# Hybrid layer: windowed pooling, gated recurrence and feed-forward with split weights

A Trainium2 kernel in raw Bass, and a series of changes to it. Each change is traced through the code, then its result is given.

Weight tiles are loaded by the sync queue into two slots of `raw`; the scalar engine writes a high part into `whi`, the vector engine writes the remainder into `wlo`, and each `unit` on the tensor engine accumulates three matmuls per `k` in a PSUM bank. The first two weight tiles arrive together in chunks and, with the next six, feed the pooling branch, and later loops run the recurrent heads, the output projection and the feed-forward blocks. In the pooling branch, `cache_tiles` transposes cached rows into bank `OT`, `cache_copy` moves them into `uu`, and `pool_means`, `pool_product`, `pool_hi` and `pool_lo` form the pooled product and its split. Nothing schedules this automatically: every order between engines is a counted semaphore wait, with `piece_used`, and from the third tile on `hi_ready` and `lo_ready`, counting two halves per weight tile.

## The inputs

The reference program's inputs, by name, type and shape:

~~~text
x_prompt: float32 [1, 256, 2048]
x_sample: float32 [8, 8, 2048]
cache_pool: float32 [1, 8, 15, 1024]
state_hgrn: float32 [1, 8, 8, 128, 128]
lb_param: float32 [2, 1024]
norm1: float32 [1, 2048]
w_in: float32 [1, 2048, 5120]
w_pool: float32 [1, 4, 256, 256]
pool_scale: float32 [1, 1024]
hg_norm: float32 [1, 1024]
w_o: float32 [1, 2048, 2048]
norm2: float32 [1, 2048]
w_gate: float32 [1, 2048, 5632]
w_up: float32 [1, 2048, 5632]
w_down: float32 [1, 5632, 2048]
norm_f: float32 [2048]
~~~

## The kernel

This version passes the check below. Parts that the changes do not touch are left out, as marked.

~~~python
from contextlib import ExitStack
import concourse.bass as bass
from concourse import mybir
F32 = mybir.dt.float32
F32R = mybir.dt.float32r
BF16 = mybir.dt.bfloat16
U32 = mybir.dt.uint32
ALU = mybir.AluOpType
ACT = mybir.ActivationFunctionType
MUL, ADD, SUB = ALU.mult, ALU.add, ALU.subtract
P = 128
D = 2048
KD = D // P
HD = D // 2
TP, NB, TS = 256, 8, 8
NS = NB * TS
HB, HS = NB // 2, NS // 2
N = TP + NS
CH = 128
NC = TP // CH
PW = 1024
WINDOWS = (2, 4, 8, 16)
NG = len(WINDOWS)
GC = PW // NG
CACHE = max(WINDOWS) - 1
HEADS = 8
FF = 5632
KF = FF // P
BLOCKS = 4
KB = KF // BLOCKS
EPS = 1e-6
LP, LS = 7, 3
PARAMS = (("norm1", KD), ("norm2", KD), ("norm_f", KD), ("lb_param", 2 * HEADS),
          ("pool_scale", PW // P), ("hg_norm", HEADS))
C_ID = 0
C_AI = C_ID + P
C_MP = C_AI + P
C_MS = C_MP + LP * P
C_BM = C_MS + LS * (NS // 2)
C_IC = C_BM + NB // 2
C_END = C_IC + NG * 16
# ... lines 42 to 44 left out
QSTEP = 32
F0 = O0 + KD
PER_BLOCK = 2 * KB + KD
PUTS = LP + LS + 2
# ... lines 49 to 67 left out
def hybrid_kernel(nc, cache_pool, state_hgrn, w_in, w_pool, w_o, w_gate, w_up, w_down,
                  consts, x_turned, w_first_two, w_first_pool, params,
                  y_turned, pool_prompt, hgrn_prompt, pool_sample, hgrn_sample):
    def by_rows(w):
        return w.rearrange("(k p) c -> p k c", p=P)
# ... lines 73 to 75 left out
    with ctx:
        def keep(name, shape, dt=F32):
            return ctx.enter_context(nc.sbuf_tensor(name, shape, dt))
        def region(stack, tensors):
            return [stack.enter_context(nc.sbuf_tensor(n, s, d)) for n, s, d in tensors]
        def passing(tensors):
            with ExitStack() as st:
                return region(st, tensors)
        def sem(name):
            return ctx.enter_context(nc.semaphore(name))
# ... lines 86 to 123 left out
        UW = CACHE + TP + NB * (CACHE + TS)
# ... lines 125 to 135 left out
        s1, s2, dg = region(late, [("s1", [P, P], F32), ("s2", [P, P], F32), ("dg", [P, N], F32)])
        late.close()
        early.close()
        bank = [ctx.enter_context(nc.psum_tensor(f"bank{i}", [P, 512], F32)) for i in range(8)]
        zb, (SA, SB, SC, TV, TK, OT) = bank[:2], bank[2:]
        ident = cst[:, C_ID:C_ID + P]
        def pcol(name, i):
            at = 0
            for n, r in PARAMS:
                if n == name:
                    return par[:, bass.ds(i + at, 1)]
                at += r
        CHUNKS = ((0, 2), (2, 4), (4, 6), (6, 8), (8, 10), (10, 12), (12, 14), (14, 16))
        BEHIND = (1, 3, 5, 7, 9, 11, 13)
        raw_loaded = [sem("raw_loaded0"), sem("raw_loaded1")]
        hi_ready, lo_ready, piece_used, unit_read = (sem(n) for n in ("hi_ready", "lo_ready", "piece_used", "unit_read"))
        ident_loaded, masks_loaded, par_loaded, wp_loaded, cache_loaded, s0_loaded = (
            sem(n) for n in ("ident_loaded", "masks_loaded", "par_loaded", "wp_loaded",
                             "cache_loaded", "s0_loaded"))
        x_loaded = [sem(f"x_loaded{chunk}") for chunk in range(len(CHUNKS))]
        w_first = [sem(f"w_first{chunk}") for chunk in range(len(CHUNKS))]
        w2_loaded = [sem("w2_loaded0"), sem("w2_loaded1")]
        first_hi, first_lo, w3_loaded = (sem(n) for n in ("first_hi", "first_lo", "w3_loaded"))
        fill_done, lb_max, lb_exp, lb_ready = (
            sem(n) for n in ("fill_done", "lb_max", "lb_exp", "lb_ready"))
        dve_link, newton_step = sem("dve_link"), sem("newton_step")
        xsq_act, xsq_dve, first_kept, rms_sum, rms_mean, rms_std, stat_mm = (
            sem(n) for n in ("xsq_act", "xsq_dve", "first_kept", "rms_sum", "rms_mean", "rms_std", "stat_mm"))
        ahi_ready, alo_ready = (sem(n) for n in ("ahi_ready", "alo_ready"))
        t_ones, tails_ready, sc_zero, acc_zero, pad_zero, cache_tr, cache_in, win_step, win_ready, fix_ready, pooled_ready = (
            sem(n) for n in ("t_ones", "tails_ready", "sc_zero", "acc_zero", "pad_zero", "cache_tr", "cache_in", "win_step", "win_ready", "fix_ready",
                             "pooled_ready"))
        pool_mm, mp_hi_s, mp_lo_s, st_tr, st_copied, out_done = (
            sem(n) for n in ("pool_mm", "mp_hi_s", "mp_lo_s", "st_tr", "st_copied", "out_done"))
        zf_tanh, f_ready, prod_ready, q_ready, qr_ready, qm_ready, kx_ready, km_ready = (
            sem(n) for n in ("zf_tanh", "f_ready", "prod_ready", "q_ready", "qr_ready", "qm_ready", "kx_ready",
                             "km_ready"))
        v_tr, k_tr, vt_ready, kt_ready, vm_ready, sc_mm, sc_put, put_go = (
            sem(n) for n in ("v_tr", "k_tr", "vt_ready", "kt_ready", "vm_ready", "sc_mm", "sc_put", "put_go"))
        v3_hi, v3_lo, k3_lo = (sem(n) for n in ("v3_hi", "v3_lo", "k3_lo"))
        st_mm, s1_ready, s2_ready, s2_stored, sdec_ready, sn_mm, sn_ready, sn_stored = (
            sem(n) for n in ("st_mm", "s1_ready", "s2_ready", "s2_stored", "sdec_ready", "sn_mm", "sn_ready", "sn_stored"))
        o_mm, o_squared, o_std, o_rec, o_scaled, o_back = (
            sem(n) for n in ("o_mm", "o_squared", "o_std", "o_rec", "o_scaled", "o_back"))
        g_act, gated, gm_hi, gm_lo, oss_fill, qm_zero = (
            sem(n) for n in ("g_act", "gated", "gm_hi", "gm_lo", "oss_fill", "qm_zero"))
        x1_sq, x1_acc, h2_hi, h2_lo = (sem(n) for n in ("x1_sq", "x1_acc", "h2_hi", "h2_lo"))
        ffn_mean, gate_act, hid_ready, hid_hi, hid_lo = (
            sem(n) for n in ("ffn_mean", "gate_act", "hid_ready", "hid_hi", "hid_lo"))
        yg_ready, x2_sq, x2_acc, last_sq, y_mean, y_scaled, y_diag, y_spread = (
            sem(n) for n in ("yg_ready", "x2_sq", "x2_acc", "last_sq", "y_mean", "y_scaled", "y_diag", "y_spread"))
        block = ctx.enter_context(nc.Block())
        def after(eng, semaphore, value):
            if not isinstance(value, int) or value > 0:
                eng.wait_ge(semaphore, value)
        HALF = ((0, 8), (8, 16))
        def first_raw(chunk):
            both = raw[:, :, :].rearrange("p s x -> p (s x)")[:, 2 * CHUNKS[chunk][0] * P:2 * CHUNKS[chunk][1] * P]
            return both.rearrange("p (k u c) -> p k u c", u=2, c=P)
        def side_by_side(w, chunk):
            return w[:, :, CHUNKS[chunk][0] * P:CHUNKS[chunk][1] * P].rearrange("p u (k c) -> p k u c", c=P)
        HALF_D = ((0, 8), (8, KB))
        Y_TOKENS = (0, P, N - P)
        Y_PIECES = ((0, 2), (2, 4), (4, 7), (7, 10), (10, 13), (13, 16))
        def blocks_of(ap, level, n):
            return ap[:, 0:n].rearrange("p (m a j) -> p m a j", a=2, j=2 ** level)
        def times(level, n, lo, t0=0):
            m, m0 = n // 2 ** (level + 1), t0 // 2 ** (level + 1)
            return tl[level][:, m0:m0 + m, lo:lo + 2].unsqueeze(3).to_broadcast([P, m, 2, 2 ** level])
        def prod_in(level, which):
            m = (N if level < LS else TP) // 2 ** (level + 1)
            return tl[level][:, 0:m, which:which + 1].rearrange("p (m a) q -> p m (a q)", a=2)
        def second_turned(ap):
            return ap[:, CH:TP][:, ::-1]
        def half_of(ap, level, a):
            return ap.rearrange("p (m a j) -> p m a j", a=2, j=2 ** level)[:, :, a, :]
        def spaced(ap):
            return ap.rearrange("p (g t) -> p g t", t=HS)[:, :, 0:2 * TS]
        def spaced_half(ap, level):
            return spaced(ap).rearrange("p g (m a j) -> p g m a j", a=2, j=2 ** level)[:, :, :, 1, :]
        def grouped(ap, level):
            return ap.rearrange("p (g m j) -> p g m j", g=NB // 2, j=2 ** level)
        def left_halves(ap, level):
            step = 2 ** (level + 1)
            return bass.AP(ap.tensor, ap.offset, [ap.ap[0], [CH + 2 ** level, NC], [step, CH // step], [1, 2 ** level]])
        def facing(ap, level, j):
            size = 2 ** (level + 1)
            return bass.AP(ap.tensor, ap.offset + HS * j + 2 ** level,
                           [ap.ap[0], [CH + HS * (CH // HS - 1 - 2 * j), NC], [size, HS // size], [1, 2 ** level]])
        def facing_out(ap, level, j):
            return bass.AP(ap.tensor, ap.offset + HS // 2 * j,
                           [ap.ap[0], [(CH + HS * (CH // HS - 1 - 2 * j)) // 2, NC], [2 ** level, HS // 2 ** (level + 1)],
                            [1, 2 ** level]])
        def right_half(ap, level):
            return ap.rearrange("p (m a j) -> p m a j", a=2, j=2 ** level)[:, :, 1, :]
        def kept(u):
            return xsq[:, 12 + u, :]
        def load_x(eng, chunk):
            k0, k1 = CHUNKS[chunk]
            eng.dma_start(x1[:, k0:k1, :], x_turned[:, k0:k1, :]).then_inc(x_loaded[chunk], 16)
        def store_turned(eng, first):
            for i in range(first, len(Y_PIECES), 2):
                a, b = Y_PIECES[i]
                eng.wait_ge(y_scaled, i + 1)
                eng.dma_start(y_turned[:, a:b, :], yg[:, a:b, :]).then_inc(out_done, 16)
        def first_weights(eng, chunk):
            k0, k1 = CHUNKS[chunk]
            eng.dma_start(raw[:, :, :].rearrange("p s x -> p (s x)").rearrange("p (k c) -> p k c", c=2 * P)[:, k0:k1, :],
                          w_first_two[:, k0:k1, :]).then_inc(w_first[chunk], 16)
        @block.sync
        def _(sp):
            def load(n, par_, view, tiles, col):
                after(sp, lo_ready, 2 * n - 6)
                k0, nk = tiles
                sp.dma_start(raw[:, par_, 0:nk * P].rearrange("p (k c) -> p k c", c=P),
                             view[:, bass.ds(k0, nk), bass.ds(col, P)]).then_inc(raw_loaded[par_], 16)
            for chunk in range(len(CHUNKS)):
                first_weights(sp, chunk)
                load_x(sp, chunk)
            def pool_tile(n, par_, tiles=(0, KD)):
                k0, k1 = tiles
                return sp.dma_start(raw[:, par_, k0 * P:k1 * P].rearrange("p (k c) -> p k c", c=P),
                                    w_first_pool[n - 2][:, k0:k1, :])
            sp.dma_start(cst[:, C_ID:C_ID + P], consts[:, C_ID:C_ID + P]).then_inc(ident_loaded, 16)
            sp.wait_ge(first_lo, 4)
            for p, tiles in enumerate(HALF):
                pool_tile(2, 0, tiles).then_inc(w2_loaded[p], 16)
            sp.wait_ge(first_lo, len(CHUNKS))
            pool_tile(3, 1).then_inc(w3_loaded, 16)
            sp.dma_start(cache_t[:, :], cache_pool[0].rearrange("b t c -> (b t) c")).then_inc(cache_loaded, 16)
            sp.dma_start(cst[:, C_AI:C_END], consts[:, C_AI:C_END]).then_inc(masks_loaded, 16)
            for n in range(U0 + 4, H0):
                sp.wait_ge(lo_ready, 2 * n - 6)
                pool_tile(n, n % 2).then_inc(raw_loaded[n % 2], 16)
                if n == U0 + 4:
                    sp.dma_start(wp[:, :, :, :], w_pool[0].rearrange("g (k p) d -> p g k d", p=P)).then_inc(wp_loaded, 16)
            sp.dma_start(pool_sample[0, :, 0:CACHE - TS, :], cache_pool[0, :, TS:CACHE, :]).then_inc(out_done, 16)
            with sp.Fori(0, HEADS) as h:
                for j, part in enumerate((2, 1, 3, 4)):
                    load(H0 + 4 * h + j, j % 2, win_v, (0, KD), part * PW + h * P)
            with sp.Fori(0, KD // 2) as i:
                for k in range(2):
                    load(O0 + 2 * i + k, k, wo_v, (0, KD), (2 * i + k) * P)
            with sp.Fori(0, BLOCKS) as b:
                with sp.Fori(0, KB) as j:
                    for k, view in enumerate((wg_v, wu_v)):
                        load(F0 + PER_BLOCK * b + 2 * j + k, k, view, (0, KD), (b * KB + j) * P)
                with sp.Fori(0, KD // 2) as j:
                    for k in range(2):
                        load(F0 + 2 * KB + PER_BLOCK * b + 2 * j + k, k, wd_v, (b * KB, KB), (2 * j + k) * P)
            store_turned(sp, 0)
            sp.wait_ge(s2_stored, 16 * HEADS)
            sp.wait_ge(sn_stored, 16 * HEADS)
            sp.wait_ge(out_done, 16 * (3 + len(Y_PIECES)))
        @block.tensor
        def _(pe):
            def unit(n, par_, rhs, halves=HALF, between=(None, None), tile_wait=None,
                     after_tile=None, own_bank=None, read=None):
                after(pe, unit_read, n - 1 if read is None else read)
                last_k = halves[1][1] - 1
                for p, (k0, k1) in enumerate(halves):
                    pe.wait_ge(hi_ready, 2 * n + p - 3)
                    pe.wait_ge(lo_ready, 2 * n + p - 3)
                    for k in range(k0, k1):
                        if tile_wait is not None:
                            tile_wait(k)
                        r_hi, r_lo = rhs(k)
                        cols = slice(k * P, (k + 1) * P)
                        out = (zb[par_] if own_bank is None else own_bank)[:, 0:N]
                        pe.matmul(out, whi[:, par_, cols], r_hi, start=(k == 0), stop=False)
                        pe.matmul(out, whi[:, par_, cols], r_lo, start=False, stop=False)
                        last = pe.matmul(out, wlo[:, par_, cols], r_hi, start=False, stop=(k == last_k))
                        if k == k1 - 1:
                            last.then_inc(piece_used, 1)
                        if after_tile is not None:
                            after_tile(k)
                    if between[p] is not None:
                        between[p]()
            def a_rhs(k):
                return a_hi[:, k, :], a_lo[:, k, :]
            def m_rhs(k):
                if k < HEADS:
                    return bp_hi[:, k, :], bp_lo[:, k, :]
                return bh_hi[:, k - HEADS, :], bh_lo[:, k - HEADS, :]
            def h_rhs(k):
                return h_hi[:, k, :], h_lo[:, k, :]
            def keep_busy(count):
                for _ in range(count):
                    pe.matmul(OT[:, :].rearrange("p (a b) -> p a b", b=P), ones[:, :],
                              ones[:, :].unsqueeze(1).to_broadcast([P, 4, P]), start=True, stop=True)
            pe.wait_ge(fill_done, 1)
            keep_busy(3)
            for k in range(KD):
                pe.wait_ge(ahi_ready, k + 1)
                pe.wait_ge(alo_ready, k + 1)
                cols = slice(k * P, (k + 1) * P)
                for chunk in range(len(CHUNKS)):
                    if k == CHUNKS[chunk][0]:
                        pe.wait_ge(first_hi, chunk + 1)
                        pe.wait_ge(first_lo, chunk + 1)
                for u in range(2):
                    out = zb[u][:, 0:N]
                    pe.matmul(out, whi[:, u, cols], a_hi[:, k, :], start=(k == 0), stop=False)
                    pe.matmul(out, whi[:, u, cols], a_lo[:, k, :], start=False, stop=False)
                    last = pe.matmul(out, wlo[:, u, cols], a_hi[:, k, :], start=False, stop=(k == KD - 1))
                    if u == 0 and k == HALF[0][1] - 1:
                        last.then_inc(piece_used, 1)
                    if k == KD - 1:
                        last.then_inc(piece_used, 1 + u)
            def rms_first():
                pe.wait_ge(fill_done, 3)
                pe.wait_ge(xsq_dve, 5)
                pe.matmul(TK[:, 0:N], ones[:, :], xsq[:, 0, :], start=True, stop=True).then_inc(rms_sum, 1)
            def cache_tiles(g):
                pe.wait_ge(ident_loaded, 16)
                pe.wait_ge(cache_loaded, 16)
                after(pe, cache_in, g)
                for c in range(2):
                    cols = slice((2 * g + c) * P, (2 * g + c + 1) * P)
                    last = pe.transpose(OT[:, c * P:c * P + NB * CACHE], cache_t[:, cols],
                                        ident[0:NB * CACHE, 0:NB * CACHE])
                last.then_inc(cache_tr, 1)
            def pool_states(g):
                pe.wait_ge(tails_ready, g + 1)
                after(pe, st_copied, g)
                for c in range(2):
                    last = pe.transpose(TK[0:NS + CACHE, c * P:(c + 1) * P], tails[:, c, :], ident)
                last.then_inc(st_tr, 1)
            def pool_product(g):
                pe.wait_ge(wp_loaded, 16)
                pe.wait_ge(pooled_ready, g + 1)
                for ct, bk in enumerate((SA, SB)):
                    if g >= 1:
                        pe.wait_ge(mp_lo_s, 2 * (g - 1) + ct + 1)
                    for kc in range(2):
                        last = pe.matmul(bk[:, 0:N], wp[:, g, kc, ct * P:(ct + 1) * P], pooled[:, kc, :],
                                         start=(kc == 0), stop=(kc == 1))
                    last.then_inc(pool_mm, 1)
            def spread_rms(k):
                if k == 9:
                    cache_tiles(0)
                    rms_first()
            def fourth_end():
                cache_tiles(2)
                pool_states(0)
            def fifth_end():
                pool_states(1)
                pool_product(0)
            def sixth_mid():
                cache_tiles(3)
            def sixth_end():
                pool_product(1)
                pool_states(2)
            pe.wait_ge(fill_done, 3)
            unit(U0 + 2, 0, a_rhs, own_bank=SC, read=0)
            unit(U0 + 3, 1, a_rhs, between=(None, lambda: cache_tiles(1)), after_tile=spread_rms, own_bank=TV, read=0)
            pe.wait_ge(first_kept, 1)
            unit(U0 + 4, 0, a_rhs, between=(None, fourth_end), read=0)
            pe.wait_ge(first_kept, 2)
            unit(U0 + 5, 1, a_rhs, between=(None, fifth_end), read=0)
            unit(U0 + 6, 0, a_rhs, between=(sixth_mid, sixth_end))
            unit(U0 + 7, 1, a_rhs, between=(None, lambda: pool_product(2)))
            def rec_scores(r, n):
                pe.wait_ge(kx_ready, (LP + 1) * (r + 1))
                after(pe, k3_lo, r)
                pe.transpose(TK[:, 0:P], kp[:, 0:CH], ident)
                pe.transpose(TK[:, P:TP], kp[:, CH:TP], ident)
# ... lines 403 to 423 left out
                for l in range(4, LP):
                    last = level(SC, (l - 4) * P, l)
                last.then_inc(sc_mm, 1)
                for c in range(NC):
# ... lines 428 to 482 left out
            def rec_back(r):
                pe.wait_ge(o_scaled, r + 1)
                pe.transpose(OT[:, 0:P], tm[:, 0, :], ident)
                pe.transpose(OT[:, P:TP], tm[:, 1, :], ident)
                pe.transpose(OT[:, TP:TP + P], tm[:, 2, :], ident).then_inc(o_back, 1)
# ... lines 488 to 490 left out
            def scored_late(n, par_, r):
                unit(n, par_, a_rhs, between=(None, lambda: rec_scores(r, n)))
            def state_and_out(n, par_, r):
                unit(n, par_, a_rhs, between=(lambda: rec_state(r), lambda: rec_out(r)))
            def turned_early(n, par_, r):
                unit(n, par_, a_rhs, between=(lambda: rec_back(r), None))
            scored_late(H0 + 3, 1, 0)
            with pe.Fori(0, HEADS - 1) as i:
# ... lines 499 to 501 left out
                scored_late(H0 + 4 * i + 7, 1, i + 1)
            def part_of(j, k0, k1, used=0):
                for k in range(k0, k1):
                    if k % 8 == 0:
# ... lines 506 to 535 left out
            def a2_tile(k):
                pe.wait_ge(h2_hi, k + 1)
                pe.wait_ge(h2_lo, k + 1)
            def rms_second():
                pe.wait_ge(x1_acc, KD)
                pe.matmul(TV[:, 0:N], ones[:, :], acc[:, :], start=True, stop=True).then_inc(stat_mm, 1)
            def ffn(b, first, final):
                n0 = F0 + PER_BLOCK * b
                if first:
                    unit(n0, 0, a_rhs, between=(rms_second, None), tile_wait=a2_tile)
                    unit(n0 + 1, 1, a_rhs)
                with pe.Fori(1 if first else 0, KB) as j:
# ... lines 548 to 550 left out
                def h_tile(k):
                    pe.wait_ge(hid_hi, KB * b + k + 1)
                    pe.wait_ge(hid_lo, KB * b + k + 1)
                unit(nd, 0, h_rhs, HALF_D, tile_wait=h_tile)
                unit(nd + 1, 1, h_rhs, HALF_D)
                with pe.Fori(1, KD // 2 - 1 if final else KD // 2) as j:
                    for k in range(2):
                        unit(nd + 2 * j + k, k, h_rhs, HALF_D)
                if final:
# ... lines 560 to 564 left out
                    def early_sum():
                        pe.wait_ge(x2_acc, KD - 1)
                        square_columns(acc, True)
                    unit(nd + KD - 2, 0, h_rhs, HALF_D)
                    unit(nd + KD - 1, 1, h_rhs, HALF_D, between=(None, early_sum))
                    pe.wait_ge(last_sq, 1)
                    square_columns(sq, False).then_inc(stat_mm, 1)
# ... lines 572 to 578 left out
        def _(act):
            def split_hi(n, par_, halves=HALF):
                act.wait_ge(raw_loaded[par_], 8 * (n - par_) - 16)
                for p, tiles in enumerate(halves):
                    hi_piece(n, par_, p, tiles)
            def hi_piece(n, par_, p, tiles):
                k0, k1 = tiles
                after(act, piece_used, 2 * n + p - 3)
                act.activation(whi[:, par_, k0 * P:k1 * P], raw[:, par_, k0 * P:k1 * P], ACT.Copy)\
                   .then_inc(hi_ready, 1)
            act.dma_start(par[:, :], params[:, :]).then_inc(par_loaded, 16)
            act.wait_ge(fill_done, 3)
            act.activation(warm[:, 0:1], epst[:, 0:1], ACT.Sqrt)
            def square(k0):
                act.activation(xsq[:, k0:k0 + 4, :], x1[:, k0:k0 + 4, :], ACT.Square).then_inc(xsq_act, 1)
            def first_piece(chunk):
                act.wait_ge(w_first[chunk], 16)
                act.activation(side_by_side(whi, chunk), first_raw(chunk), ACT.Copy).then_inc(first_hi, 1)
            def cache_copy(g):
                act.wait_ge(cache_tr, g + 1)
                after(act, pooled_ready, g - 1)
                act.wait_ge(pad_zero, 1)
                for c in range(2):
                    seqs = uu[:, g % 2, c, CACHE + TP:UW].rearrange("p (b t) -> p b t", b=NB)[:, :, 0:CACHE]
                    last = act.activation(seqs, OT[:, c * P:c * P + NB * CACHE].rearrange("p (b t) -> p b t", b=NB),
                                          ACT.Copy)
                last.then_inc(cache_in, 1)
            first_piece(0)
            act.wait_ge(par_loaded, 16)
            for k in range(KD):
                for chunk in range(len(CHUNKS)):
                    if k == CHUNKS[chunk][0]:
                        act.wait_ge(x_loaded[chunk], 16)
                act.activation(a_hi[:, k, :], x1[:, k, :], ACT.Copy, scale=pcol("norm1", k)).then_inc(ahi_ready, 1)
                if k in BEHIND:
                    first_piece(BEHIND.index(k) + 1)
            square(0)
            act.wait_ge(w2_loaded[0], 16)
            hi_piece(2, 0, 0, HALF[0])
            square(4)
            act.wait_ge(w2_loaded[1], 16)
            hi_piece(2, 0, 1, HALF[1])
            square(8)
            square(12)
            act.wait_ge(w3_loaded, 16)
            hi_piece(3, 1, 0, HALF[0])
            hi_piece(3, 1, 1, HALF[1])
            act.wait_ge(xsq_dve, 2)
            for u in range(2):
                act.wait_ge(piece_used, 2 * u + 2)
                act.activation(kept(u), zb[u][:, 0:N], ACT.Copy).then_inc(first_kept, 1)
            split_hi(U0 + 4, 0)
            cache_copy(0)
            act.wait_ge(rms_sum, 1)
            act.activation(xsq[:, 1, :], TK[:, 0:N], ACT.Sqrt, bias=epst[:, 0:1], scale=1.0 / D).then_inc(rms_std, 1)
            act.activation(xsq[:, 2, :], TK[:, 0:N], ACT.Identity, bias=epst[:, 0:1], scale=1.0 / D).then_inc(rms_mean, 1)
            def tail_copy(g):
                act.wait_ge(unit_read, U0 + 2 * g + 2)
                act.wait_ge(cache_in, g + 1)
                after(act, st_tr, g)
                for c in range(2):
                    row = uu[:, g % 2, c, :]
                    act.activation(tails[:, c, 0:NS].rearrange("p (b t) -> p b t", b=NB),
                                   row[:, CACHE + TP:UW].rearrange("p (b t) -> p b t", b=NB)[:, :, CACHE:CACHE + TS],
                                   ACT.Copy)
                    last = act.activation(tails[:, c, NS:], row[:, TP:TP + CACHE], ACT.Copy)
                last.then_inc(tails_ready, 1)
            def state_copy(g):
                act.wait_ge(st_tr, g + 1)
                act.activation(st_new[:, g * TP:(g + 1) * TP], TK[0:NS + CACHE, 0:TP], ACT.Copy).then_inc(st_copied, 1)
            def pool_hi(g):
                for ct, bk in enumerate((SA, SB)):
                    j = 2 * g + ct
                    act.wait_ge(pool_mm, j + 1)
                    act.activation(bp_hi[:, j, :], bk[:, 0:N], ACT.Copy, scale=pcol("pool_scale", j)).then_inc(mp_hi_s, 1)
            cache_copy(1)
            split_hi(U0 + 5, 1)
            tail_copy(0)
            act.wait_ge(lb_max, 1)
            act.activation(lbt[:, 1:3, :], lbt[:, 1:3, :], ACT.Exp).then_inc(lb_exp, 1)
            tail_copy(1)
            cache_copy(2)
            state_copy(0)
            split_hi(U0 + 6, 0)
            act.wait_ge(raw_loaded[1], 8 * (U0 + 6) - 16)
            hi_piece(U0 + 7, 1, 0, HALF[0])
            state_copy(1)
            pool_hi(0)
            hi_piece(U0 + 7, 1, 1, HALF[1])
            tail_copy(2)
            cache_copy(3)
            split_hi(U0 + 8, 0)
            pool_hi(1)
            state_copy(2)
            pool_hi(2)
            def forget(h, n):
                act.wait_ge(unit_read, n + 1)
                act.activation(zf[:, :], zf[:, :], ACT.Tanh, scale=0.5).then_inc(zf_tanh, 1)
                after(act, kx_ready, (LP + 1) * h)
                after(act, qr_ready, (LP + 1) * h)
                act.wait_ge(zf_tanh, h + 1)
                act.activation(tl[0][:, :, 1:3], zf[:, :].rearrange("p (m a) -> p m a", a=2), ACT.Identity,
                               bias=lbt[:, 3, bass.ds(h, 1)], scale=lbt[:, 5, bass.ds(h, 1)]).then_inc(f_ready, 1)
            def silu_q(h, n):
                act.wait_ge(unit_read, n + 1)
                act.activation(zq[:, :], zq[:, :], ACT.Silu).then_inc(q_ready, 1)
            def silu_g(g, n):
                act.wait_ge(unit_read, n + 1)
                after(act, gm_lo, g)
                act.activation(ga[:, :], zf[:, :], ACT.Silu).then_inc(g_act, 1)
# ... lines 689 to 715 left out
            def rec_scale(r):
                act.wait_ge(newton_step, 3 * (r + 2))
                for i in range(3):
                    last = act.activation(tm[:, i, :], OT[:, i * P:(i + 1) * P], ACT.Copy, scale=stat[:, 3 + i:4 + i])
                last.then_inc(o_scaled, 1)
# ... lines 721 to 728 left out
            def load_s0(h):
                act.wait_ge(o_mm, h)
                act.wait_ge(sdec_ready, h)
                act.dma_start(s0[:, :, :], state_hgrn[0, :, bass.ds(h, 1), :, :].rearrange("b o k v -> k (b o) v"))\
                   .then_inc(s0_loaded, 16)
# ... lines 734 to 740 left out
            def gate_split(h):
                act.wait_ge(gated, h + 1)
                act.activation(bh_hi[:, h, :], ga[:, :], ACT.Copy).then_inc(gm_hi, 1)
# ... lines 744 to 782 left out
            rec_squares(HEADS - 1, silu_next=False)
            act.wait_ge(raw_loaded[0], 8 * (O0 + 2) - 16)
            hi_piece(O0 + 2, 0, 0, HALF[0])
            rec_scale(HEADS - 1)
# ... lines 787 to 789 left out
            def h2_part(j):
                act.wait_ge(unit_read, O0 + j + 1)
                act.activation(a_hi[:, j, :], x1[:, j, :], ACT.Copy, scale=pcol("norm2", j)).then_inc(h2_hi, 1)
# ... lines 793 to 798 left out
            def silu(n):
                act.wait_ge(unit_read, n + 1)
                act.activation(sg[:, :], zg[:, :], ACT.Silu).then_inc(gate_act, 1)
            def hidden_hi(c, j):
                act.wait_ge(hid_ready, c + 1)
                act.activation(h_hi[:, j, :], hid[:, :], ACT.Copy).then_inc(hid_hi, 1)
            def ffn(b, first, final):
                n0 = F0 + PER_BLOCK * b
                def pair(j, halves):
                    split_hi(n0 + 2 * j + 1, 1)
                    silu(n0 + 2 * j)
                    split_hi(n0 + 2 * j + 2, 0, halves)
                    hidden_hi(KB * b + j, j)
# ... lines 812 to 824 left out
                def y_part(j):
                    act.wait_ge(unit_read, nd + j + 1)
                    act.activation(yg[:, j, :], x1[:, j, :], ACT.Copy, scale=pcol("norm_f", j)).then_inc(yg_ready, 1)
# ... lines 828 to 858 left out
        def _(dve):
            links = [0]
            def link(ins):
                links[0] += 1
                ins.then_inc(dve_link, 1)
                dve.wait_ge(dve_link, links[0])
            def split_lo(n, par_, halves=HALF):
                for p, tiles in enumerate(halves):
                    lo_piece(n, par_, p, tiles)
            def lo_piece(n, par_, p, tiles):
                dve.wait_ge(hi_ready, 2 * n + p - 3)
                cols = slice(tiles[0] * P, tiles[1] * P)
                dve.tensor_tensor(wlo[:, par_, cols], raw[:, par_, cols], whi[:, par_, cols].bitcast(F32), SUB)\
                   .then_inc(lo_ready, 1)
            def done(n):
                dve.wait_ge(piece_used, 2 * n + 2)
            def scaled(n, par_, out):
                done(n)
                return dve.tensor_tensor(out, zb[par_][:, 0:N], rbc[:, :], MUL)
# ... lines 878 to 883 left out
            def split_rest(out_lo, src, out_hi):
                return dve.tensor_tensor(out_lo, src, out_hi.bitcast(F32), SUB)
# ... lines 886 to 895 left out
            def lower_bound_max():
# ... lines 897 to 900 left out
                dve.tensor_tensor(lbt[:, 2, :], rows[:, 1, :], lbt[:, 0, :], SUB).then_inc(lb_max, 1)
            def lower_bound():
                dve.wait_ge(lb_exp, 1)
                link(dve.tensor_tensor(lbt[:, 3, :], lbt[:, 1, :], lbt[:, 2, :], ADD))
                link(dve.reciprocal(lbt[:, 0, :], lbt[:, 3, :]))
                link(dve.tensor_tensor(lbt[:, 4, :], lbt[:, 1, :], lbt[:, 0, :], MUL))
                dve.tensor_scalar(lbt[:, 5, :], lbt[:, 4, :], -0.5, 0.5, MUL, ADD)
                dve.tensor_scalar(lbt[:, 3, :], lbt[:, 4, :], 0.5, 0.5, MUL, ADD).then_inc(lb_ready, 1)
            def first_piece(chunk):
                dve.wait_ge(first_hi, chunk + 1)
                dve.tensor_tensor(side_by_side(wlo, chunk), first_raw(chunk),
                                  side_by_side(whi, chunk).bitcast(F32), SUB).then_inc(first_lo, 1)
            first_piece(0)
            for k in range(KD):
# ... lines 915 to 921 left out
            def fold(out, a, b, count):
                dve.tensor_tensor(out, a, b, ADD).then_inc(xsq_dve, 1)
                dve.wait_ge(xsq_dve, count)
# ... lines 925 to 936 left out
                def step(ins):
                    newtons[0] = newtons[0] + 1
                    ins.then_inc(newton_step, 1)
                    dve.wait_ge(newton_step, newtons[0])
# ... lines 941 to 949 left out
            def u_part(ft):
                g, c = ft // 2, ft % 2
                if g:
                    done(U0 + ft)
                else:
                    dve.wait_ge(first_kept, ft + 1)
                after(dve, pooled_ready, g - 1)
                after(dve, tails_ready, g - 1)
                row = uu[:, g % 2, c, :]
                z = kept(c) if g == 0 else (SC, TV)[c] if g == 1 else zb[c]
                dve.tensor_tensor(row[:, CACHE:CACHE + TP], z[:, 0:TP], rbc[:, 0:TP], MUL)
                dve.tensor_tensor(row[:, CACHE + TP:UW].rearrange("p (b t) -> p b t", b=NB)[:, :, CACHE:CACHE + TS],
                                  z[:, TP:N].rearrange("p (b t) -> p b t", b=NB),
                                  rbc[:, TP:N].rearrange("p (b t) -> p b t", b=NB), MUL).then_inc(unit_read, 1)
            def pool_means(g):
                win = (wa, wb, wa, wb)[g]
                inv = 1.0 / WINDOWS[g]
                dve.wait_ge(win_ready, g + 1)
                after(dve, pool_mm, 2 * g)
                dve.tensor_tensor(pooled[:, :, 0:16], win[:, :, CACHE:CACHE + 16],
                                  cst[:, C_IC + 16 * g:C_IC + 16 * g + 16].unsqueeze(1).to_broadcast([P, 2, 16]),
                                  MUL).then_inc(fix_ready, 1)
                for c in range(2):
                    def seqs(ap):
                        return ap[:, c, CACHE + TP:UW].rearrange("p (b t) -> p b t", b=NB)[:, :, CACHE:CACHE + TS]
                    dve.scalar_tensor_tensor(out=pooled[:, c, TP:N].rearrange("p (b t) -> p b t", b=NB),
                                             in0=seqs(win), scalar=inv, in1=seqs(uu[:, g % 2]), op0=MUL, op1=SUB)
                dve.scalar_tensor_tensor(out=pooled[:, :, 16:TP], in0=win[:, :, CACHE + 16:CACHE + TP], scalar=inv,
                                         in1=uu[:, g % 2, :, CACHE + 16:CACHE + TP], op0=MUL, op1=SUB)
                dve.wait_ge(fix_ready, g + 1)
                dve.tensor_tensor(pooled[:, :, 0:16], pooled[:, :, 0:16], uu[:, g % 2, :, CACHE:CACHE + 16], SUB)\
                   .then_inc(pooled_ready, 1)
            def pool_lo(g):
                for ct, bk in enumerate((SA, SB)):
                    j = 2 * g + ct
                    dve.wait_ge(mp_hi_s, j + 1)
                    dve.scalar_tensor_tensor(out=bp_lo[:, j, :], in0=bk[:, 0:N], scalar=pcol("pool_scale", j),
                                             in1=bp_hi[:, j, :].bitcast(F32), op0=MUL, op1=SUB).then_inc(mp_lo_s, 1)
            lo_piece(U0 + 4, 0, 1, HALF[1])
            u_part(0)
            u_part(1)
            lo_piece(U0 + 5, 1, 0, HALF[0])
            u_part(2)
            u_part(3)
            dve.wait_ge(masks_loaded, 16)
            lo_piece(U0 + 5, 1, 1, HALF[1])
            pool_means(0)
            u_part(4)
            split_lo(U0 + 6, 0)
            lo_piece(U0 + 7, 1, 0, HALF[0])
            pool_means(1)
            pool_lo(0)
            u_part(5)
            lo_piece(U0 + 7, 1, 1, HALF[1])
            lower_bound()
            u_part(6)
            split_lo(U0 + 8, 0)
            pool_lo(1)
            pool_means(2)
            pool_lo(2)
            u_part(7)
            def products(h):
                dve.wait_ge(f_ready, h + 1)
                after(dve, sdec_ready, h)
                after(dve, kx_ready, (LP + 1) * h)
                for l in range(LP):
                    if l:
                        dve.wait_ge(prod_ready, LP * h + l)
                    m = (N if l < LS else TP) // 2 ** (l + 1)
                    dve.tensor_tensor(tl[l + 1][:, 0:m // 2, 1:3], prod_in(l, 1), prod_in(l, 2), MUL)\
                       .then_inc(prod_ready, 1)
# ... lines 1021 to 1035 left out
            def mask(col, n, l, rows=P):
                m = cst[0:rows, col:col + n].bitcast(U32)
                return m.rearrange("p (m j) -> p m j", j=2 ** l)
            def rec_scores(r):
# ... lines 1040 to 1045 left out
                def put_level(bk, at_, l):
                    put(right_half(sc[:, :, :].rearrange("p c t -> p (c t)"), l), mask(C_MP + l * P, P, l),
                        bk[:, at_:at_ + P].rearrange("p (m j) -> p m j", j=2 ** l))
                after(dve, o_mm, r)
                dve.wait_ge(sc_mm, 3 * r + 1)
                for l in range(4, LP):
                    put_level(SC, (l - 4) * P, l)
                dve.wait_ge(sc_mm, 3 * r + 2)
                put(sc[:, :, :], cst[:, C_ID:C_ID + NC * P].bitcast(U32).rearrange("p (c t) -> p c t", c=NC),
# ... lines 1055 to 1071 left out
            def rec_state(r):
                dve.wait_ge(st_mm, r + 1)
                after(dve, s2_stored, 16 * r)
                dve.tensor_copy(s1[:, :], SC[:, 0:P]).then_inc(s1_ready, 1)
                dve.wait_ge(s1_ready, r + 1)
                dve.scalar_tensor_tensor(out=s2[:, :], in0=s1[:, :], scalar=tl[LP][:, 0, 2:3],
                                         in1=SC[:, P:2 * P], op0=MUL, op1=ADD).then_inc(s2_ready, 1)
            def rec_sample_state(r):
                dve.wait_ge(sn_mm, r + 1)
# ... lines 1081 to 1092 left out
            def turned_bank():
                return OT[:, 0:TP], spaced(OT[:, TP:TP + P])
# ... lines 1095 to 1102 left out
            def gate_lo(r):
                dve.wait_ge(gm_hi, r + 1)
                split_rest(bh_lo[:, r, :], ga[:, :], bh_hi[:, r, :]).then_inc(gm_lo, 1)
            def values(n, par_):
                done(n)
                turned(n, par_).then_inc(unit_read, 1)
# ... lines 1109 to 1162 left out
            def mixed_sum(j, k):
                done(O0 + j)
                dve.tensor_tensor(x1[:, j, :], x1[:, j, :], zb[k][:, 0:N], ADD).then_inc(unit_read, 1)
            def mixed_lo(j):
                dve.wait_ge(h2_hi, j + 1)
                dve.scalar_tensor_tensor(out=a_lo[:, j, :], in0=x1[:, j, :], scalar=pcol("norm2", j),
                                         in1=a_hi[:, j, :].bitcast(F32), op0=MUL, op1=SUB).then_inc(h2_lo, 1)
# ... lines 1170 to 1209 left out
                def down(j, par_):
                    done(nd + j)
                    dve.tensor_tensor(x1[:, j, :], x1[:, j, :], zb[par_][:, 0:N], ADD).then_inc(unit_read, 1)
# ... lines 1213 to 1246 left out
        def _(pool):
# ... lines 1248 to 1255 left out
            for g, w in enumerate(WINDOWS):
                pool.wait_ge(unit_read, U0 + 2 * g + 2)
                pool.wait_ge(cache_in, g + 1)
                after(pool, pooled_ready, g)
# ... lines 1260 to 1341 left out
INS = ["cache_pool", "state_hgrn", "w_in", "w_pool", "w_o", "w_gate", "w_up", "w_down"]
OUTS = [(P, KD, N), (1, 1, CACHE, PW), (1, 1, HEADS, P, P), (1, NB, CACHE, PW), (1, NB, HEADS, P, P)]
def kernel(**inputs):
# ... lines 1345 to 1358 left out
    args = [nc.dram_tensor(n, a.shape, mybir.dt.from_np(a.dtype), kind="ExternalInput").ap() for n, a in arrays.items()]
    args += [nc.dram_tensor(f"out_{i}", s, F32, kind="ExternalOutput").ap() for i, s in enumerate(OUTS)]
# ... lines 1361 to 1366 left out
~~~

## The check

Each version is built for the chip and then run in the instruction-level simulator with its race detector on. The run must end, and the outputs must be finite and agree with the reference within bounds. A version can fail by a data race (a PSUM bank conflict among them), a semaphore race, a deadlock, NaN or inf, wrong values, a read of memory that it has not written, or a refusal by the build. The simulator fills memory that was never written with NaN and refuses most reads of bytes that still belong to an earlier tile.

## Change 1, to the kernel above

~~~diff
--- before.py
+++ after.py
@@ -145,8 +145,8 @@
                 if n == name:
                     return par[:, bass.ds(i + at, 1)]
                 at += r
-        CHUNKS = ((0, 2), (2, 4), (4, 6), (6, 8), (8, 10), (10, 12), (12, 14), (14, 16))
-        BEHIND = (1, 3, 5, 7, 9, 11, 13)
+        CHUNKS = ((0, 1), (1, 2), (2, 4), (4, 6), (6, 8), (8, 10), (10, 12), (12, 14), (14, 16))
+        BEHIND = (0, 1, 3, 5, 7, 9, 11, 13)
         raw_loaded = [sem("raw_loaded0"), sem("raw_loaded1")]
         hi_ready, lo_ready, piece_used, unit_read = (sem(n) for n in ("hi_ready", "lo_ready", "piece_used", "unit_read"))
         ident_loaded, masks_loaded, par_loaded, wp_loaded, cache_loaded, s0_loaded = (
@@ -154,8 +154,8 @@
                              "cache_loaded", "s0_loaded"))
         x_loaded = [sem(f"x_loaded{chunk}") for chunk in range(len(CHUNKS))]
         w_first = [sem(f"w_first{chunk}") for chunk in range(len(CHUNKS))]
-        w2_loaded = [sem("w2_loaded0"), sem("w2_loaded1")]
-        first_hi, first_lo, w3_loaded = (sem(n) for n in ("first_hi", "first_lo", "w3_loaded"))
+        first_hi, first_lo, w2_loaded, w3_loaded = (
+            sem(n) for n in ("first_hi", "first_lo", "w2_loaded", "w3_loaded"))
         fill_done, lb_max, lb_exp, lb_ready = (
             sem(n) for n in ("fill_done", "lb_max", "lb_exp", "lb_ready"))
         dve_link, newton_step = sem("dve_link"), sem("newton_step")
@@ -257,9 +257,9 @@
                 return sp.dma_start(raw[:, par_, k0 * P:k1 * P].rearrange("p (k c) -> p k c", c=P),
                                     w_first_pool[n - 2][:, k0:k1, :])
             sp.dma_start(cst[:, C_ID:C_ID + P], consts[:, C_ID:C_ID + P]).then_inc(ident_loaded, 16)
-            sp.wait_ge(first_lo, 4)
-            for p, tiles in enumerate(HALF):
-                pool_tile(2, 0, tiles).then_inc(w2_loaded[p], 16)
+            sp.wait_ge(first_lo, 5)
+            for tiles in HALF:
+                pool_tile(2, 0, tiles).then_inc(w2_loaded, 16)
             sp.wait_ge(first_lo, len(CHUNKS))
             pool_tile(3, 1).then_inc(w3_loaded, 16)
             sp.dma_start(cache_t[:, :], cache_pool[0].rearrange("b t c -> (b t) c")).then_inc(cache_loaded, 16)
@@ -373,7 +373,6 @@
                     last.then_inc(pool_mm, 1)
             def spread_rms(k):
                 if k == 9:
-                    cache_tiles(0)
                     rms_first()
             def fourth_end():
                 cache_tiles(2)
@@ -382,12 +381,12 @@
                 pool_states(1)
                 pool_product(0)
             def sixth_mid():
+                pool_product(1)
                 cache_tiles(3)
             def sixth_end():
-                pool_product(1)
                 pool_states(2)
             pe.wait_ge(fill_done, 3)
-            unit(U0 + 2, 0, a_rhs, own_bank=SC, read=0)
+            unit(U0 + 2, 0, a_rhs, between=(lambda: cache_tiles(0), None), own_bank=SC, read=0)
             unit(U0 + 3, 1, a_rhs, between=(None, lambda: cache_tiles(1)), after_tile=spread_rms, own_bank=TV, read=0)
             pe.wait_ge(first_kept, 1)
             unit(U0 + 4, 0, a_rhs, between=(None, fourth_end), read=0)
@@ -613,10 +612,10 @@
                 if k in BEHIND:
                     first_piece(BEHIND.index(k) + 1)
             square(0)
-            act.wait_ge(w2_loaded[0], 16)
+            act.wait_ge(w2_loaded, 16)
             hi_piece(2, 0, 0, HALF[0])
             square(4)
-            act.wait_ge(w2_loaded[1], 16)
+            act.wait_ge(w2_loaded, 32)
             hi_piece(2, 0, 1, HALF[1])
             square(8)
             square(12)
@@ -627,8 +626,8 @@
             for u in range(2):
                 act.wait_ge(piece_used, 2 * u + 2)
                 act.activation(kept(u), zb[u][:, 0:N], ACT.Copy).then_inc(first_kept, 1)
+            cache_copy(0)
             split_hi(U0 + 4, 0)
-            cache_copy(0)
             act.wait_ge(rms_sum, 1)
             act.activation(xsq[:, 1, :], TK[:, 0:N], ACT.Sqrt, bias=epst[:, 0:1], scale=1.0 / D).then_inc(rms_std, 1)
             act.activation(xsq[:, 2, :], TK[:, 0:N], ACT.Identity, bias=epst[:, 0:1], scale=1.0 / D).then_inc(rms_mean, 1)
@@ -660,16 +659,14 @@
             cache_copy(2)
             state_copy(0)
             split_hi(U0 + 6, 0)
-            act.wait_ge(raw_loaded[1], 8 * (U0 + 6) - 16)
-            hi_piece(U0 + 7, 1, 0, HALF[0])
             state_copy(1)
             pool_hi(0)
-            hi_piece(U0 + 7, 1, 1, HALF[1])
+            split_hi(U0 + 7, 1)
+            pool_hi(1)
             tail_copy(2)
             cache_copy(3)
+            state_copy(2)
             split_hi(U0 + 8, 0)
-            pool_hi(1)
-            state_copy(2)
             pool_hi(2)
             def forget(h, n):
                 act.wait_ge(unit_read, n + 1)
@@ -994,18 +991,17 @@
             dve.wait_ge(masks_loaded, 16)
             lo_piece(U0 + 5, 1, 1, HALF[1])
             pool_means(0)
+            pool_means(1)
             u_part(4)
             split_lo(U0 + 6, 0)
-            lo_piece(U0 + 7, 1, 0, HALF[0])
-            pool_means(1)
             pool_lo(0)
+            lower_bound()
             u_part(5)
-            lo_piece(U0 + 7, 1, 1, HALF[1])
-            lower_bound()
+            split_lo(U0 + 7, 1)
+            pool_lo(1)
+            pool_means(2)
             u_part(6)
             split_lo(U0 + 8, 0)
-            pool_lo(1)
-            pool_means(2)
             pool_lo(2)
             u_part(7)
             def products(h):
~~~

The change splits the first chunk into two, counts both loads of the third weight tile on one `w2_loaded`, and reorders the pooling work on three engines. Two things are to be checked: whether `w2_loaded` at 16 proves that the half of `raw` read by `hi_piece(2, 0, 0, HALF[0])` has landed, and whether `pool_product(1)` in `sixth_mid` waits only on work that can finish before it.

`pool_tile(2, 0, tiles).then_inc(w2_loaded, 16)` is issued twice in succession with no wait between, for tiles 0 to 7 and then 8 to 15 of slot 0. The scalar engine waits for `w2_loaded` at 16 and reads tiles 0 to 7. The Trainium skill ("DMA: Bandwidth & Descriptors") states that a 128-partition transfer runs on 16 DMA engines, each adding 1 when its own share lands, and that a second transfer in flight on the same semaphore can fill the count. Eight engines that finish both shares give 16 while the other eight still owe partitions of tiles 0 to 7. Only 32 is unambiguous.

`pool_product(1)` waits for `pooled_ready` at 2 and `mp_lo_s` at 1 and 2. `pool_means(1)` needs `pool_mm` at 2, given by `pool_product(0)` in `fifth_end`; `pool_lo(0)` needs `mp_hi_s` from `pool_hi(0)`, which waits for that same product. Neither needs the second half of unit 6, so this place holds.

At the first, `hi_piece(2, 0, 0, HALF[0])` may read old weights of the first two tiles.

Verdict: it fails with a semaphore race.

Result: the version failed with a semaphore race.

~~~text
SemaphoreRace: Activation (I-3050) waits for semaphore $132 w2_loaded >= 16, which can be met by SP (I-72) (incremented it to 16) and also by SP (I-73) (incremented it to 32): on hardware the wait may pass after either.
~~~

## Change 2, to the kernel above

~~~diff
--- before.py
+++ after.py
@@ -627,8 +627,8 @@
             for u in range(2):
                 act.wait_ge(piece_used, 2 * u + 2)
                 act.activation(kept(u), zb[u][:, 0:N], ACT.Copy).then_inc(first_kept, 1)
+            cache_copy(0)
             split_hi(U0 + 4, 0)
-            cache_copy(0)
             act.wait_ge(rms_sum, 1)
             act.activation(xsq[:, 1, :], TK[:, 0:N], ACT.Sqrt, bias=epst[:, 0:1], scale=1.0 / D).then_inc(rms_std, 1)
             act.activation(xsq[:, 2, :], TK[:, 0:N], ACT.Identity, bias=epst[:, 0:1], scale=1.0 / D).then_inc(rms_mean, 1)
@@ -660,16 +660,14 @@
             cache_copy(2)
             state_copy(0)
             split_hi(U0 + 6, 0)
-            act.wait_ge(raw_loaded[1], 8 * (U0 + 6) - 16)
-            hi_piece(U0 + 7, 1, 0, HALF[0])
             state_copy(1)
             pool_hi(0)
-            hi_piece(U0 + 7, 1, 1, HALF[1])
+            split_hi(U0 + 7, 1)
+            pool_hi(1)
             tail_copy(2)
             cache_copy(3)
+            state_copy(2)
             split_hi(U0 + 8, 0)
-            pool_hi(1)
-            state_copy(2)
             pool_hi(2)
             def forget(h, n):
                 act.wait_ge(unit_read, n + 1)
~~~

The change moves `cache_copy(0)` ahead of `split_hi(U0 + 4, 0)` and reorders the later scalar-engine splits, pool copies and state copies. Two things are to be checked: whether `cache_copy(0)` gets its `cache_tr` count without anything that the scalar engine issues after it, and whether `pool_hi(1)`, now ahead of `tail_copy(2)`, gets its `pool_mm` counts from a `pool_product(1)` that needs no later scalar-engine work.

`cache_copy(0)` waits for `cache_tr` at 1, given by `cache_tiles(0)` at `if k == 9:` inside `unit(U0 + 3, ...)`. That unit has `read=0` and needs `hi_ready` and `lo_ready` at 3 and 4; the `hi_piece` calls for tiles 2 and 3 supply `hi_ready` 1 to 4 and stand before `cache_copy(0)`. The cache load follows the sync queue's wait for `first_lo` at 8, which the tensor engine has itself passed at `k` 14. `split_hi(U0 + 4, 0)` supplies only `hi_ready` 5 and 6, for tile 4, after that unit.

`pool_hi(1)` waits for `pool_mm` at 3 and 4 from `pool_product(1)` in `sixth_end`, which needs `pooled_ready` at 2 and `mp_lo_s` at 2. `pool_means(1)` stands behind `lo_piece(U0 + 7, 1, 0, HALF[0])`, which needs `hi_ready` at 11; `split_hi(U0 + 7, 1)` gives 11 and 12 before `pool_hi(1)`, on `piece_used` 11 and 12 from unit 5. `pool_lo(0)` needs `pool_hi(0)`, also earlier. `cache_tiles(3)`, ahead of that product, needs `cache_in` at 3 from the earlier `cache_copy(2)`. The `tails_ready` count of `tail_copy(2)` is first needed by `pool_states(2)`, which follows `pool_product(1)`, so no circle forms.

Verdict: it passes the check.

Result: the version passed the check.

## Change 3, to the kernel above

~~~diff
--- before.py
+++ after.py
@@ -257,7 +257,7 @@
                 return sp.dma_start(raw[:, par_, k0 * P:k1 * P].rearrange("p (k c) -> p k c", c=P),
                                     w_first_pool[n - 2][:, k0:k1, :])
             sp.dma_start(cst[:, C_ID:C_ID + P], consts[:, C_ID:C_ID + P]).then_inc(ident_loaded, 16)
-            sp.wait_ge(first_lo, 4)
+            sp.wait_ge(first_lo, 5)
             for p, tiles in enumerate(HALF):
                 pool_tile(2, 0, tiles).then_inc(w2_loaded[p], 16)
             sp.wait_ge(first_lo, len(CHUNKS))
@@ -373,7 +373,6 @@
                     last.then_inc(pool_mm, 1)
             def spread_rms(k):
                 if k == 9:
-                    cache_tiles(0)
                     rms_first()
             def fourth_end():
                 cache_tiles(2)
@@ -387,7 +386,7 @@
                 pool_product(1)
                 pool_states(2)
             pe.wait_ge(fill_done, 3)
-            unit(U0 + 2, 0, a_rhs, own_bank=SC, read=0)
+            unit(U0 + 2, 0, a_rhs, between=(lambda: cache_tiles(0), None), own_bank=SC, read=0)
             unit(U0 + 3, 1, a_rhs, between=(None, lambda: cache_tiles(1)), after_tile=spread_rms, own_bank=TV, read=0)
             pe.wait_ge(first_kept, 1)
             unit(U0 + 4, 0, a_rhs, between=(None, fourth_end), read=0)
@@ -627,8 +626,8 @@
             for u in range(2):
                 act.wait_ge(piece_used, 2 * u + 2)
                 act.activation(kept(u), zb[u][:, 0:N], ACT.Copy).then_inc(first_kept, 1)
+            cache_copy(0)
             split_hi(U0 + 4, 0)
-            cache_copy(0)
             act.wait_ge(rms_sum, 1)
             act.activation(xsq[:, 1, :], TK[:, 0:N], ACT.Sqrt, bias=epst[:, 0:1], scale=1.0 / D).then_inc(rms_std, 1)
             act.activation(xsq[:, 2, :], TK[:, 0:N], ACT.Identity, bias=epst[:, 0:1], scale=1.0 / D).then_inc(rms_mean, 1)
~~~

The change raises the `first_lo` wait before `pool_tile(2, 0, tiles)` to 5, moves `cache_tiles(0)` into the middle of `unit(U0 + 2, ...)`, and issues `cache_copy(0)` before `split_hi(U0 + 4, 0)`. Two things are to be checked: whether `first_lo` reaches 5 without needing that load, and whether `cache_tiles(0)` and `cache_copy(0)` each wait only on work issued independently of what follows them.

Chunk 4 is tiles 8 and 9, loaded through `w_first[4]` into slot 1 of `raw`. The scalar engine issues `first_piece(4)` behind `k` 7, inside its first loop, and reaches `act.wait_ge(w2_loaded[0], 16)` only after that loop. The vector engine's piece needs just `first_hi` at 5. Count 5 so arrives without the new load, and it includes chunks 0 to 3, which are all 2048 columns of slot 0.

`cache_tiles(0)` now runs after `k` 7 of `unit(U0 + 2, ...)` and waits for `ident_loaded` and `cache_loaded`; `after(pe, cache_in, 0)` emits no wait. The sync queue issues the cache load behind `first_lo` at 5 and 8, and the tensor engine has itself passed `first_lo` at 8 at `k` 14. The first half of unit 2 needs `hi_ready` at 1, from `hi_piece(2, 0, 0, HALF[0])`, ahead of `cache_copy(0)`. That copy gets `cache_tr` at 1 without `split_hi(U0 + 4, 0)`, and its `cache_in` increment makes `cache_tiles(1)` wait until bank `OT` has been read.

Verdict: it passes the check.

Result: the version passed the check.

## Change 4, on top of change 3

~~~diff
--- before.py
+++ after.py
@@ -145,8 +145,8 @@
                 if n == name:
                     return par[:, bass.ds(i + at, 1)]
                 at += r
-        CHUNKS = ((0, 2), (2, 4), (4, 6), (6, 8), (8, 10), (10, 12), (12, 14), (14, 16))
-        BEHIND = (1, 3, 5, 7, 9, 11, 13)
+        CHUNKS = ((0, 1), (1, 2), (2, 4), (4, 6), (6, 8), (8, 10), (10, 12), (12, 14), (14, 16))
+        BEHIND = (0, 1, 3, 5, 7, 9, 11, 13)
         raw_loaded = [sem("raw_loaded0"), sem("raw_loaded1")]
         hi_ready, lo_ready, piece_used, unit_read = (sem(n) for n in ("hi_ready", "lo_ready", "piece_used", "unit_read"))
         ident_loaded, masks_loaded, par_loaded, wp_loaded, cache_loaded, s0_loaded = (
@@ -386,7 +386,7 @@
                 pool_product(1)
                 pool_states(2)
             pe.wait_ge(fill_done, 3)
-            unit(U0 + 2, 0, a_rhs, between=(lambda: cache_tiles(0), None), own_bank=SC, read=0)
+            unit(U0 + 2, 0, a_rhs, own_bank=SC, read=0)
             unit(U0 + 3, 1, a_rhs, between=(None, lambda: cache_tiles(1)), after_tile=spread_rms, own_bank=TV, read=0)
             pe.wait_ge(first_kept, 1)
             unit(U0 + 4, 0, a_rhs, between=(None, fourth_end), read=0)
~~~

The change splits the first weight chunk into two, extends `BEHIND` to match, and drops the `between` argument from `unit(U0 + 2, ...)`. Two things are to be checked: whether `first_lo` at 5 means that all of slot 0 of `raw` has been read before `pool_tile(2, 0, tiles)` overwrites it, and whether `cache_tr` and `cache_in` still reach every count that `cache_copy` and `cache_tiles` wait for.

`sp.wait_ge(first_lo, 5)` now counts chunks (0, 1), (1, 2), (2, 4), (4, 6) and (6, 8), which end at `k` 8. At 256 columns per tile pair that is column 2048, the end of slot 0. `BEHIND` has eight entries for chunks 1 to 8, each issued before the `k` that begins its chunk. The slot is read in full before the overwrite.

In the version it starts from, `spread_rms` calls only `rms_first()`, and the removed `between` held the one call of `cache_tiles(0)`. Three calls remain: `cache_tiles(1)`, `cache_tiles(2)` and `cache_tiles(3)`, the first at the end of `unit(U0 + 3, ...)`. With `g` 1, `after(pe, cache_in, g)` waits for `cache_in` at 1. That increment can come only from `cache_copy(0)`, which first waits for `cache_tr` at 1. `cache_tr` stands at 0, and only `cache_tiles` raises it.

The tensor engine cannot pass unit 3, and the scalar engine cannot pass `cache_copy(0)`. `split_hi(U0 + 4, 0)` behind it never issues, `hi_ready` stays at 4, and the vector engine's pieces of tile 4, which need 5 and 6, stop too.

Verdict: it deadlocks.

Result: the version deadlocked.

~~~text
DeadlockException: Deadlock detected!
simulate(): machine quiescent with 21 timeline(s) still parked — deadlock:
  core 0 I-3065: parked on SemWait { wait: SyncWait { sync_type: semaphore, id: 155, ant_name: Some("cache_tr"), wait_mode: sem_ge_imm, wait_value: Some(1), wait_reg: None }, receive_overhead_ns: 4 }
  core 0 I-4127: parked on SemWait { wait: SyncWait { sync_type: semaphore, id: 102, ant_name: Some("hi_ready"), wait_mode: sem_ge_imm, wait_value: Some(5), wait_reg: None }, receive_overhead_ns: 7 }
  core 0 I-4129: parked on DeviceAcquire { device: Engine { engine: DVE, component: WAIT_STAGE }, role: OTHER, parts: DeviceParts { mask: 65535, mode: 0 } }
  core 0 I-4131: parked on DeviceAcquire { device: Engine { engine: DVE, component: WAIT_STAGE }, role: OTHER, parts: DeviceParts { mask: 65535, mode: 0 } }
[cut]
~~~
